# A change to a kernel

A Trainium2 kernel in raw Bass. Each change is traced through the code before it is run; then its result is given, and at the end why.

## The inputs

From the reference program:

~~~python
D_MODEL = 1024
BATCH = 1
SEQ = 512
DEPTH = 1
DEC_BATCH = 8
DEC_SEQ = 8
PAST_LEN = 4096
PAGE_SIZE = 128
CHUNK = 128
A_GROUPS = 4
A_WIDTH = 1024
A_GDIM = A_WIDTH // A_GROUPS
DN_HEADS = 8
DN_KDIM = 128
DN_VDIM = 128
DN_QK = DN_HEADS * DN_KDIM
DN_V = DN_HEADS * DN_VDIM
DN_CONV_CH = 2 * DN_QK + DN_V
CONV_W = 4
DN_CHUNK = 64
N_GROUPS = 4
EXP_PER_GROUP = 8
N_EXPERTS = N_GROUPS * EXP_PER_GROUP
TOP_K = 2
D_EXPERT = 256
N_MOD = 6
EPS = 1e-6
IN_SIZES = (A_WIDTH, A_WIDTH, DN_CONV_CH, DN_V, DN_HEADS, DN_HEADS, D_MODEL, D_MODEL)
IN_WIDTH = A_WIDTH * 2 + DN_CONV_CH + DN_V + DN_HEADS * 2 + D_MODEL * 2
kernel_name = 'hybrid_gmlp_gdn_hmoe_step'
~~~

The reference program's inputs, by name, type and shape:

~~~text
x_prompt: float32 [1, 512, 1024]
x_sample: float32 [8, 8, 1024]
c_prompt: float32 [1, 1024]
c_sample: float32 [8, 1024]
state_conv: float32 [1, 8, 3, 3072]
state_delta: float32 [1, 8, 8, 128, 128]
w_ada: float32 [1, 1024, 6144]
b_ada: float32 [1, 6144]
norm1: float32 [1, 1024]
norm2: float32 [1, 1024]
w_in: float32 [1, 1024, 8208]
conv_w: float32 [1, 4, 3072]
a_log: float32 [1, 8]
dt_bias: float32 [1, 8]
dn_norm: float32 [1, 128]
ln_v_w: float32 [1, 1024]
ln_v_b: float32 [1, 1024]
w_s: float32 [1, 4, 128, 128]
b_s: float32 [1, 4, 128]
w_pa: float32 [1, 1024, 1024]
w_pb: float32 [1, 1024, 1024]
w_o: float32 [1, 1024, 1024]
w_rg: float32 [1, 1024, 4]
b_rg: float32 [1, 4]
w_re: float32 [1, 1024, 32]
b_re: float32 [1, 32]
w_e_gate: float32 [1, 4, 8, 1024, 256]
w_e_up: float32 [1, 4, 8, 1024, 256]
w_e_down: float32 [1, 4, 8, 256, 1024]
final_norm: float32 [1024]
~~~

## The kernel

This version passes the check below. Parts that the changes do not touch are left out, as marked.

~~~python
import math
import numpy as np
import concourse.bass as bass
from concourse import mybir
from contextlib import ExitStack, contextmanager
F32 = mybir.dt.float32
BF16 = mybir.dt.bfloat16
I32 = mybir.dt.int32
U32 = mybir.dt.uint32
U16 = mybir.dt.uint16
ALU = mybir.AluOpType
ACT = mybir.ActivationFunctionType
AX = mybir.AxisListType
D = 1024
KC = D // 128
SEQ = 512
NB, NS = 8, 8
TOK = SEQ + NB * NS
HALF = TOK // 2
NT = 5
ROWS = [128] * 4 + [NB * NS]
# ... lines 22 to 24 left out
GW = 512
# ... lines 26 to 29 left out
def tile_cols(t):
    return slice(128 * t, 128 * t + ROWS[t])
def load_ada_half(sp, w_ada, i, h, to, arrived):
    for b in range(2):
        col = D * b + 512 * h
        sp.dma_start(to.rearrange("p (c b n) -> p c b n", c=4, b=2)[:, :, b],
                     w_ada[512 * i:512 * i + 512, col:col + 512].rearrange("(c p) n -> p c n", p=128)).then_inc(arrived, 16)
class Stream:
    def __init__(self, nc, ctx, ins):
        self.ring = ctx.enter_context(nc.sbuf_tensor("w_ring", [128, 2, KC, GW], F32))
# ... lines 40 to 42 left out
        def add(name, w, col, width=GW):
            self.at[name] = len(self.src)
            self.src.append((w[:, col:col + width].rearrange("(c p) n -> p c n", p=128), width))
        for name, col, n in (("zv", 1024, 2), ("zu", 0, 2)):
            for j in range(n):
                add(f"{name}{j}", w_in, col + GW * j)
        for j in (2, 3, 0, 1, 4, 5):
            add(f"qkv{j}", w_in, 2048 + GW * j)
        for j in range(2):
            add(f"zz{j}", w_in, 5120 + GW * j)
        for gate, col, w in (("ga", 6160, ins["w_pa"][0]), ("gb", 7184, ins["w_pb"][0])):
            for j in range(2):
                add(f"{gate}{j}", w_in, col + GW * j)
                add(f"{gate}p{j}", w, GW * j)
        add("o0", ins["w_o"][0], 0)
    def load(self, sp, n, free=None):
# ... lines 59 to 75 left out
    def sem(name):
        mine.append(nc.alloc_semaphore(name=name))
        return mine[-1]
# ... lines 79 to 92 left out
def build_ident(nc, m, step):
    g = nc.gpsimd
    step(g.memset(m.ident[:, :], 0.0))
    step(g.affine_select(out=m.ident[:, :], in_=m.ident[:, :], compare_op=ALU.not_equal, fill=1.0, base=0, pattern=[[-1, 128]],
# ... lines 97 to 99 left out
def build_constants(nc, m, step):
    g = nc.gpsimd
    def keep(ap, pattern, base, mult, op=ALU.is_ge, fill=0.0):
        step(g.affine_select(out=ap, in_=ap, compare_op=op, fill=fill, base=base, pattern=pattern,
# ... lines 104 to 116 left out
def phase_front(nc, m, ins, outs, st, psum):
    with ExitStack() as ctx:
        sb = lambda name, shape, dt=F32: ctx.enter_context(nc.sbuf_tensor(name, shape, dt))
        sem = ctx.enter_context(semaphores(nc))
        wada = sb("w_ada_slots", [128, 2, KC, GW])
        c9 = sb("c9", [9, D])
        cT = sb("cT", [128, KC, 32])
        bada = sb("bada", [128, 12, 128])
        mod = sb("mod", [128, 12, 128])
# ... lines 126 to 131 left out
        xt = sb("xt", [128, NT, D])
        T = nc.alloc_sbuf_tensor_at("zu_T", [128, 4, 4, HALF], F32, offset=xt_at)
        sq = sb("x_sq", [128, D])
        ss = sb("x_ss", [128, NT])
        rs = sb("x_rs", [128, NT])
        vn = sb("vn", [128, NT, D])
        lnw, lnb = sb("lnw", [128, D]), sb("lnb", [128, D])
# ... lines 139 to 145 left out
        rstd = sb("v_rstd", [128, NT])
# ... lines 147 to 149 left out
        S = nc.alloc_sbuf_tensor_at("zu_S", [128, 2, 4, 128], F32, offset=srow_at)
# ... lines 151 to 155 left out
        s1, xsq, xrs, xsc, xtr, xev = sem("pT_done"), sem("x_squared"), sem("x_rstd"), sem("x_scaled"), sem("x_tr"), sem("x_ev")
# ... lines 157 to 166 left out
        early, late = slice(0, HALF), slice(HALF, TOK)
# ... lines 168 to 173 left out
        def load_ada(sp, j):
            sp.dma_start(wada[:, j % 2], w_ada[:, GW * j:GW * j + GW].rearrange("(c p) n -> p c n", p=128)).then_inc(aslot[j % 2], 16)
        with nc.Block() as block:
            @block.sync
            def _(sp):
# ... lines 179 to 198 left out
                for q in range(4):
                    sp.dma_start(m.mod_dram.rearrange("r (j q c) -> q r j c", q=4, c=128)[q][:, 4:12],
                                 mod[32 * q:32 * q + 9, 4:12]).then_inc(modst, 16)
# ... lines 202 to 204 left out
            def _(pool):
# ... lines 206 to 213 left out
                g.memset(ss[:, :], 1.0).then_inc(init, 1)
# ... lines 215 to 217 left out
                for t in range(NT):
                    pool.wait_ge(xsq, t + 1)
                    q = rs[:, t:t + 1]
                    g.tensor_scalar(q, ss[:, t:t + 1], 1.0 / D, EPS, ALU.mult, ALU.add).then_inc(xstep, 1)
# ... lines 222 to 225 left out
                g.tensor_scalar(rstd[:, :], mv[:, :, 1], EPS, None, ALU.add).then_inc(rsd, 1)
                pool.wait_ge(rsd, 1)
                g.tensor_tensor(rstd[:, :], rstd[:, :], m.half[:, 0:NT], ALU.pow).then_inc(rsd, 1)
# ... lines 229 to 237 left out
            def _(act):
# ... lines 239 to 241 left out
                for t in range(4):
                    act.dma_start(xt[:, t, :], ins["x_prompt"][0, tile_cols(t), :]).then_inc(xloaded[t], 16)
                act.dma_start(xt[0:64, 4, :], ins["x_sample"].rearrange("b s d -> (b s) d")).then_inc(xloaded[4], 16)
# ... lines 245 to 250 left out
                for t in range(NT):
                    act.wait_ge(xloaded[t], 16)
                    if t:
                        act.wait_ge(xsq, t)
                    a.activation(sq[0:ROWS[t], :], xt[0:ROWS[t], t, :], ACT.Square, accum_out=ss[0:ROWS[t], t:t + 1]).then_inc(xsq, 1)
                    if t == 0:
                        act.wait_ge(init, 2)
                        for q in range(4):
                            act.dma_start(bada[32 * q:32 * q + 9, 0:4].rearrange("p (h k) c -> p h (k c)", h=2),
                                          ins["b_ada"][0, D * (q // 2):D * (q // 2) + D].rearrange("(h x n) -> x h n", h=2, x=2)[q % 2].partition_broadcast(9)).then_inc(bloaded, 16)
# ... lines 261 to 271 left out
                for i, (j, t) in enumerate(ZV_ORDER):
                    act.wait_ge(vmm, i + 1)
                    a.activation(vn[0:ROWS[t], t, GW * j:GW * j + GW], psum[zv_rows(j, t), zv_bank(i), :], ACT.Gelu).then_inc(vev, 1)
# ... lines 275 to 289 left out
                for i in range(PAIRS):
                    c = PLAIN + 2 * i
                    act.wait_ge(zmm, 7 * i + 1)
                    a.copy(m.aT[:, c, early], zu_bank(i, 0)).then_inc(p1d, 1)
# ... lines 294 to 297 left out
            def _(pe):
# ... lines 299 to 312 left out
                def mod_transposes(h):
                    pe.wait_ge(adaev, 2 * h + 2)
                    for k in (2 * h, 2 * h + 1):
                        last = te.transpose(psum[:, 6, 128 * k:128 * k + 128], mod[:, k, :], m.ident[:, :])
# ... lines 317 to 349 left out
                def zv_half(t, h):
                    if t == 2 and h == 0:
                        pe.wait_ge(xev, 5)
                    for c in range(4 * h, 4 * h + 4):
                        if t == 0:
                            pe.wait_ge(hod if c % 2 else hev, c // 2 + 1)
                        last = te.matmul(psum[:, zv_bank(t), :], m.hT[:, c, tile_cols(t)], zv0[:, c, :], start=c == 0, stop=c == KC - 1)
# ... lines 357 to 368 left out
                for i, (j, t) in enumerate(ZV_ORDER):
# ... lines 370 to 373 left out
                    elif i == 5:
# ... lines 375 to 377 left out
                        for c in range(KC):
                            for k, w in enumerate((zv0, zv1)):
                                last = te.matmul(psum[zv_rows(k, 4), k, :], m.hT[:, c, tile_cols(4)], w[:, c, :],
                                                 start=c == 0, stop=c == KC - 1, tile_position=(0, 64 * k))
                        last.then_inc(vmm, 2)
                    else:
                        pe.wait_ge(vev, i - 1)
                        for c in range(KC):
                            last = te.matmul(psum[:, zv_bank(i), :], m.hT[:, c, tile_cols(t)], zv1[:, c, :], start=c == 0, stop=c == KC - 1)
# ... lines 387 to 440 left out
                for c in range(KC):
# ... lines 442 to 444 left out
                    for t in range(4):
                        te.matmul(psum[:, c % 2, tile_cols(t)], vn[:, t, cs], wmT[:, c // 2, :], start=True, stop=True)
                    te.matmul(psum[:, 6 + c % 2, 0:64], vn[0:64, 4, cs], wmTn[:, c // 2, :], start=True, stop=True).then_inc(smm, 1)
            @block.vector
            def _(dve):
# ... lines 450 to 453 left out
                def add_bias(j):
                    bank = (4 if j < 9 else 6) + j % 2
                    dve.wait_ge(adamm, j + 1)
                    v.tensor_tensor(mod[:, j, :], psum[:, bank, 0:128], bada[:, j, :], ALU.add).then_inc(adaev, 1)
# ... lines 458 to 460 left out
                def keep_x(t):
                    dve.wait_ge(xtr, t + 1)
                    b = 2 + 2 * (t % 2)
                    v.tensor_copy(m.hT[:, :, tile_cols(t)].rearrange("p (a c) t -> p a c t", a=2),
# ... lines 465 to 479 left out
                def modulate(h):
                    ks, cs = slice(2 * h, 2 * h + 2), slice(4 * h, 4 * h + 4)
                    dve.wait_ge(adamm, 2 * h + 2)
                    v.tensor_tensor(mod[:, ks, :].rearrange("p m c -> p (m c)"), psum[:, 7, 256 * h:256 * h + 256],
# ... lines 484 to 536 left out
                def pair_sums(i):
                    c = PLAIN + 2 * i
                    a0, a1, b0, b1 = m.aT[:, c, early], m.aT[:, c, late], m.aT[:, c + 1, early], m.aT[:, c + 1, late]
# ... lines 540 to 567 left out
                for t in range(NT):
                    r = ROWS[t]
                    dve.wait_ge(vev, 7 + t if t < 4 else 6)
                    for j in range(2):
                        last = v.bn_stats(stats[0:r, t, j, :], vn[0:r, t, GW * j:GW * j + GW])
# ... lines 573 to 582 left out
                for t in range(NT):
                    r = ROWS[t]
                    v.tensor_scalar(vn[0:r, t, :], vn[0:r, t, :], mv[0:r, t, 0:1], rstd[0:r, t:t + 1],
# ... lines 586 to 625 left out
def phase_mid(nc, m, ins, outs, st, psum):
    with ExitStack() as ctx:
        sem = ctx.enter_context(semaphores(nc))
        two = lambda name: [sem(f"{name}_{g}") for g in range(2)]
        base, zz_base = m.mid_base, m.zz_base
        def at(name, shape, offset, dt=F32, start=None):
            return nc.alloc_sbuf_tensor_at(name, shape, dt, offset=(base if start is None else start) + offset)
# ... lines 633 to 712 left out
        qT = lambda t, hh: qkvT[:, hh, tile_cols(t)]
        kT = lambda t, hh: qkvT[:, H + hh, tile_cols(t)]
        vT = lambda t, hh: qkvT[:, 2 * H + hh, tile_cols(t)]
# ... lines 716 to 720 left out
        on_of = lambda t, g: qkvT[0:ROWS[t], hs(g), tile_cols(t)] if t < NEW else qkvT[0:64, hs(g), 0:128]
# ... lines 722 to 752 left out
        with nc.Block() as block:
# ... lines 754 to 818 left out
            def _(pool):
                p = nc.gpsimd
                p.memset(wba[:, :, :], 0.0).then_inc(init, 1)
                p.memset(m.ss[:, :, :], 1.0).then_inc(init, 1)
# ... lines 823 to 827 left out
                for q in range(4):
                    p.affine_select(out=sel[:, :], in_=sel[:, :], compare_op=ALU.not_equal, fill=1.0, base=-32 * q, pattern=[[-1, 16]],
# ... lines 830 to 839 left out
                def gates():
                    pool.wait_ge(qsq, 8)
                    pool.wait_ge(aprep, 8)
                    sk = m.ss[:, :, H:2 * H]
# ... lines 844 to 852 left out
                def scales():
                    pool.wait_ge(qsq, 16)
                    step(p.tensor_scalar(rr[:, :, H:2 * H], m.ss[:, :, 0:H], EPS, None, ALU.add))
# ... lines 856 to 907 left out
            def _(act):
# ... lines 909 to 922 left out
                def square(n):
# ... lines 924 to 926 left out
                    for t in range(4):
                        cs = slice(128 * t, 128 * t + 128)
                        a.activation(sqb[:, cs], psum[:, 4, cs], ACT.Square, accum_out=m.ss[:, t, CH[n]:CH[n] + 1])
                    a.activation(sqn[:, :], psum[0:64, 5, 0:128], ACT.Square, accum_out=m.ss[0:64, 4, CH[n]:CH[n] + 1]).then_inc(qsq, 1)
# ... lines 931 to 1081 left out
                def square_o(t):
                    for g in G2:
# ... lines 1084 to 1086 left out
                        a.activation(sq_of(t)[0:ROWS[t], hs(g)], on_of(t, g), ACT.Square).then_inc(sqd[g], 1)
# ... lines 1088 to 1113 left out
            def _(pe):
                te = nc.tensor
                def qk_transposes(n):
# ... lines 1117 to 1119 left out
                    for t in range(NT):
                        last = te.transpose(psum[0:ROWS[t], 4 + t // 4, 128 * (t % 4):128 * (t % 4) + 128], qkvT[:, CH[n], tile_cols(t)], m.ident[:, :])
# ... lines 1122 to 1135 left out
                def between(n):
# ... lines 1137 to 1144 left out
                    if n == 2:
                        pe.wait_ge(baev, 1)
                        pe.wait_ge(init, 10)
                        for t in range(NT):
                            last = te.matmul(psum[0:ROWS[t], 6, 16 * t:16 * t + 16], baT[:, tile_cols(t)], sel[:, :], start=True, stop=True)
# ... lines 1150 to 1436 left out
            def _(dve):
# ... lines 1438 to 1611 left out
                def gate(t):
                    rows = ROWS[t]
                    for g in G2:
                        dve.wait_ge(otr[g], t + 1)
                        z = zzT[:, hs(g), tile_cols(t)]
# ... lines 1617 to 1697 left out
ORDER = (0, 4, 1, 2, 3)
POS = {t: p for p, t in enumerate(ORDER)}
PROWS = [ROWS[t] for t in ORDER]
EARLY_POS = 3
# ... lines 1702 to 1708 left out
class Region:
    def __init__(self, nc, offset):
        self.nc, self.offset = nc, offset
    def __call__(self, name, shape, dt=F32):
        x = self.nc.alloc_sbuf_tensor_at(name, shape, dt, offset=self.offset)
        size = 2 if dt == BF16 else 4
        for n in shape[1:]:
            size *= n
        self.offset += -(-size // 32) * 32
        return x
def expert_memory(nc, m):
    ring = m.ring_base
    weights = lambda name, offset: nc.alloc_sbuf_tensor_at(name, [128, 2, 2, KC, DE], F32, offset=offset)
    rows = lambda name, offset: nc.alloc_sbuf_tensor_at(name, [128, 2, 2, D], F32, offset=offset)
    m.spare = (ring + 49152, ring + 83968)
    base = m.merge_base = m.q_base
    m.gu = [weights("w_gate_up0", ring + 51200), weights("w_gate_up1", ring + 16384),
            weights("w_gate_up2", base)]
    m.wd = [rows("w_down0", base + 32768), rows("w_down1", ring), rows("w_down2", base + 103616), rows("w_down3", base + 87232)]
    m.kept_rows = base
    m.y_base, m.gu_base = ring, ring + 51200
# ... lines 1730 to 1737 stand in the diff
        self.gmax, self.gsum, self.gx = small("gmax", [128, NT]), small("gsum", [128, NT]), small("gx", [128, NT, NG])
        self.gone, self.pen, self.mx = small("gone", [128, NT, NG]), small("pen", [128, NT, NG]), small("mx", [128, NT])
        self.mv, self.both = small("mv", [128, 2, NT]), small("both", [128, NT, NE], BF16)
        self.v = small("slot_value", [128, 2, NT])
        assert small.offset <= m.spare[0] + 2048
        self.em = Region(nc, m.spare[1] + 4096)("em", [128, NT, NE])
        keep = Region(nc, m.merge_base + 49152)
# ... lines 1745 to 1757 stand in the diff
        self.split = sem("r_parts")
        self.table_done, self.weight_logits = sem("table_done"), sem("r_weight_logits")
        self.n = 0
        self.strict, self.onesb, self.odd = m.rcb[:, 0:128], m.rcb[:, 128:256], m.rcb[:, 276:308]
        self.low = m.rcb[:, 256:266].rearrange("p (k t) -> p k t", k=2)
        self.high = m.rcb[:, 266:276].rearrange("p (k t) -> p k t", k=2)
def choose_experts(nc, dve, m, r, lo, hi, part):
    v = nc.vector
    n = hi - lo
    at = slice(lo, hi)
    def step(i):
        r.n += 1
        i.then_inc(r.step, 1)
        dve.wait_ge(r.step, r.n)
    bc = lambda x, k: x.unsqueeze(2).broadcast_to([128, n, k])
    tt = lambda out, a, b, op: step(v.tensor_tensor(out, a, b, op))
    glog, elog = m.logits[:, at, 0:NG], m.logits[:, at, NG:36].rearrange("p t (g e) -> p t g e", g=NG)
    gmax, gone, pen, mx, em = r.gmax[:, at], r.gone[:, at, :], r.pen[:, at, :], r.mx[:, at], r.em[:, at, :]
    def first_of(out, k):
        tt(out, out, m.rc[:, 0:k].unsqueeze(1).broadcast_to([128, n, k]), ALU.mult)
        step(v.tensor_reduce(mx, out, AX.X, ALU.max))
# ... lines 1779 to 1801 left out
    for x, part in enumerate((r.high, r.low)):
        for k in range(2):
            last = v.tensor_tensor(r.parts[:, x, k, at, :], r.onehot_step[:, k, at, :],
                                   part[:, k, at].unsqueeze(2).broadcast_to([128, hi - lo, NE // 2]), ALU.mult)
def slot_rows_of(nc, dve, m, r, lo, hi, counts):
    v = nc.vector
    at, n = slice(lo, hi), hi - lo
    def step(i):
        r.n += 1
        i.then_inc(r.step, 1)
        dve.wait_ge(r.step, r.n)
    dve.wait_ge(r.counted, 1 if lo == 0 else 2)
    for k in range(2):
        i = v.tensor_tensor(r.prod[:, k, at, :], r.one[:, k, at, :], counts.rearrange("p (t e) -> p t e", e=NE), ALU.mult)
        if k:
            step(i)
    for k in range(2):
        i = v.tensor_reduce(r.v[:, k, at], r.prod[:, k, at, :], AX.X, ALU.add)
        if k:
            step(i)
    for k in range(2):
# ... lines 1823 to 1828 stand in the diff
    sg = sb(18432, "gate_sig", [128, 4, TOK])
    tmp = sb(27648, "pair_sums", [128, 2, 4, HALF])
    Taz = m.Taz
    m.ints = sb(50688, "ints", [128, 128], I32)
    ss, rstd = sb(96256, "x2_ss", [128, NT + 1]), sb(96288, "x2_rstd", [128, NT])
    wr = Region(nc, m.spare[0])("w_router", [128, KC, 36])
    S = sb(51200, "S_weights", [128, 2, 3, 4, 128])
    Th = sb(63488, "T_h", [128, 3, 4, HALF])
    wo1 = sb(63488, "w_o_second", [128, KC, GW])
    modp = sb(79872, "mod_prompt", [128, 3, D])
    n2 = sb(92160, "norm2b", [128, D])
    junk = sb(18432, "x2_sq_out", [128, D], BF16)
    xs = sb(20480, "x2_step", [128, 2, GW])
    h2 = sb(24576, "h2", [128, 2, D])
    modn = sb(51200, "mod_new", [128, 3, D])
    h2T = Region(nc, m.spare[1])("h2T", [128, KC, 128])
    xld, mld, nld, rld = sem("x2_loaded"), sem("mod_loaded"), sem("mod_new_loaded"), sem("router_loaded")
    gev, mev, init = sem("gate_ev"), sem("m_ev"), sem("m_init")
    prod, win, sd, td, hd = sem("pair_mm"), sem("pair_sum"), sem("S_done"), sem("T_done"), sem("T_h_done")
    p1d = sem("p1_kept")
    omm, oev, x2d, sc2 = sem("o_mm"), sem("o_ev"), sem("x2_done"), sem("sc2_done")
# ... lines 1850 to 1857 stand in the diff
    first = st.at["ga0"]
    mod = lambda p: modn if ORDER[p] == 4 else modp
    PAIRS = 14
    tile_of = lambda i: i // 2 + 1
    gate = lambda i: tile_of(i) % 2 == 0
    gev_after = lambda i: 4 + 2 * sum(gate(k) for k in range(i + 1))
    mev_after = lambda i: sum((0 if gate(k) else 2 if tile_of(k) < 4 else 4) for k in range(i + 1))
    mixer = lambda q: m.aT if q < 4 else m.zzT
    half = token_half
# ... lines 1867 to 1872 stand in the diff
                sp.dma_start(wo1[:, :, :], ins["w_o"][0][:, GW:].rearrange("(c p) n -> p c n", p=128)).then_inc(o1ld, 16)
        sp.wait_ge(prod, 7 * PAIRS)
        load_gate_up(sp, m, ins, 0, (0, 1))
        sp.wait_ge(win, 7 * PAIRS)
        sp.wait_ge(mev, mev_after(PAIRS - 1))
        load_down(sp, m, ins, 0, (0, 1))
# ... lines 1879 to 1897 stand in the diff
        p.memset(m.logits[:, :, :], 0.0).then_inc(init, 1)
        n = [0]
        def step(i):
            n[0] += 1
            i.then_inc(rconst, 1)
            pool.wait_ge(rconst, n[0])
        route_constants(nc, m, step)
        pool.wait_ge(prod, 84)
        pool.dma_start(wr[:, :, 0:NG], ins["w_rg"][0].rearrange("(c p) n -> p c n", p=128)).then_inc(rld, 16)
        pool.dma_start(wr[:, :, NG:36], ins["w_re"][0].rearrange("(c p) n -> p c n", p=128)).then_inc(rld, 16)
        pool.dma_start(m.rbias[:, 0:NG], ins["b_rg"][0].partition_broadcast(128)).then_inc(rld, 16)
        pool.dma_start(m.rbias[:, NG:36], ins["b_re"][0].partition_broadcast(128)).then_inc(rld, 16)
        pool.wait_ge(prod, 7 * PAIRS)
        p.memset(r.ones[:, :], 1.0).then_inc(init, 1)
        for t in range(NT):
            pool.wait_ge(xsq, t + 1)
            q = rstd[:, t:t + 1]
            p.tensor_scalar(q, ss[:, t:t + 1], 1.0 / D, EPS, ALU.mult, ALU.add).then_inc(rsd, 1)
            pool.wait_ge(rsd, 2 * t + 1)
            if t == END:
                pool.wait_ge(xsq, NT + 1)
                p.tensor_scalar(q, ss[:, NT:NT + 1], 1.0 / D, q, ALU.mult, ALU.add).then_inc(rsd, 1)
                pool.wait_ge(rsd, 2 * t + 2)
# ... lines 1921 to 1929 stand in the diff
        w0 = st.ring[:, first % 2]
        for n in range(4):
            a.activation(sg[:, n, :].rearrange("p (a t) -> p a t", a=6), w0[:, 0:6, 128 * n:128 * n + 96], ACT.Sigmoid).then_inc(gev, 1)
        for i in range(PAIRS):
            j, u = i % 2, tmp[:, i % 2]
            act.wait_ge(prod, 7 * i + 1)
            if i >= 2:
                act.wait_ge(win, 7 * (i - 1))
                act.wait_ge(gev, gev_after(i - 2))
                act.wait_ge(mev, mev_after(i - 2))
            a.copy(u[:, 0, :], psum[:, 7 * i % 8, 0:HALF]).then_inc(p1d, 1)
            if not gate(i):
                continue
            act.wait_ge(mev, mev_after(i))
            act.wait_ge(win, 7 * i + 6)
            a.activation(sg[:, j, :].rearrange("p (a t) -> p a t", a=2), u[:, 0:2, :], ACT.Sigmoid).then_inc(gev, 1)
            act.wait_ge(win, 7 * i + 7)
            a.activation(sg[:, j + 2, :].rearrange("p (a t) -> p a t", a=2), u[:, 2:4, :], ACT.Sigmoid).then_inc(gev, 1)
        act.wait_ge(prod, 7 * PAIRS)
        for b in range(NB):
            act.dma_start(modn[NS * b:NS * b + NS], m.mod_dram[1 + b, 2 * D:5 * D].partition_broadcast(NS)).then_inc(nld, 16)
            act.dma_start(modn[64 + NS * b:64 + NS * b + NS, 0, :], m.mod_dram[1 + b, 2 * D:3 * D].partition_broadcast(NS)).then_inc(nld, 16)
        act.wait_ge(mev, mev_after(PAIRS - 1))
        act.wait_ge(init, 3)
        act.wait_ge(mld, 32)
        act.wait_ge(win, 7 * PAIRS)
        a.copy(h2[64:65, 1, :], modp[64:65, 1, :]).then_inc(shd, 1)
        def square(p):
            rows = PROWS[p]
# ... lines 1959 to 1970 stand in the diff
        def keep_h2T(p):
            rows = PROWS[p] + (PROWS[p] == 64)
            act.wait_ge(h2tr, p + 1)
            if p:
                act.wait_ge(lmm, p)
            a.copy(h2T[:, :, 0:rows].rearrange("p (a c) t -> p a c t", a=2),
                   psum[:, 4:6, :].rearrange("p a (c t) -> p a c t", t=128)[:, :, :, 0:rows]).then_inc(h2ev, 1)
        def keep_half(j):
            act.wait_ge(x4tr, j + 1)
            act.wait_ge(lmm, END)
            a.copy(h2T[:, 4 * j:4 * j + 4, :].rearrange("p c t -> p (c t)"), psum[:, 4 + j, :]).then_inc(h2ev, 1)
        square(0)
        for p in range(1, END):
            store_h2(p - 1)
            keep_h2T(p - 1)
            square(p)
        store_h2(END - 1)
        keep_h2T(END - 1)
# ... lines 1989 to 1995 stand in the diff
        te = nc.tensor
        def product(i, k, w, x):
            n = 7 * i + k
            if n >= 8 and (n - 8) % 7 == 0:
                pe.wait_ge(p1d, (n - 8) // 7 + 1)
            elif n >= 8:
                pe.wait_ge(win, 7 * ((n - 8) // 7) + (0, 2, 1, 5, 4, 6, 7)[(n - 8) % 7])
            for c in range(4):
                last = te.matmul(psum[:, n % 8, 0:HALF], w[:, c, :], x[:, c, :], start=c == 0, stop=c == 3)
            last.then_inc(prod, 1)
        for i in range(PAIRS):
            q, j = tile_of(i), i % 2
            if j == 0:
                w = st.wait(pe, first + q)
            X = m.hT if gate(i) else mixer(q)
            T = Th if gate(i) else Taz
            product(i, 0, w[:, 0:4, n0(j)], half(X, 0, 0))
            product(i, 1, w[:, 4:8, n0(j)], half(X, 1, 0))
            pe.wait_ge(sd, 4 * i + 4)
            if gate(i):
                pe.wait_ge(hd, 4)
# ... lines 2017 to 2027 left out
        def o_half(p, j, cs):
            tile, i = ORDER[p], 2 * p + j
            if i >= 4 and cs[0] == 0:
                pe.wait_ge(oev, i - 3)
            for c in cs:
                last = te.matmul(psum[:, i % 4, :], mT[:, c, tile_cols(tile)], wo[j][:, c, :], start=c == 0, stop=c == KC - 1)
            if cs[-1] == KC - 1:
                last.then_inc(omm, 1)
        def o_new(p):
            for c in range(KC):
                for j in range(2):
                    last = te.matmul(psum[64 * j:64 * j + 64, (2 * p + j) % 4, :], mT[:, c, tile_cols(4)], wo[j][:, c, :],
                                     start=c == 0, stop=c == KC - 1, tile_position=(0, 64 * j))
            last.then_inc(omm, 2)
        def h2_transposes(p):
            rows = PROWS[p] + (PROWS[p] == 64)
            pe.wait_ge(h2d, p + 1)
# ... lines 2045 to 2048 left out
            for c in range(KC):
                last = te.transpose(psum[:, 4 + c // 4, 128 * (c % 4):128 * (c % 4) + rows],
                                    h2[0:rows, p % 2, 128 * c:128 * c + 128], m.ident[0:rows, 0:rows])
            last.then_inc(h2tr, 1)
        def last_transposes(j):
            pe.wait_ge(xwd, j + 1)
            pe.wait_ge(h2ev, END)
            for c in range(4):
                last = te.transpose(psum[:, 4 + j, 128 * c:128 * c + 128], h2[:, END % 2, GW * j + 128 * c:GW * j + 128 * c + 128], m.ident[:, :])
            last.then_inc(x4tr, 1)
        def logits(p, cs=range(KC)):
            rows = PROWS[p] + (PROWS[p] == 64)
            pe.wait_ge(h2ev, p + 1 + cs[0] // 4)
            pe.wait_ge(rld, 64)
            if p >= 2:
                pe.wait_ge(ld, p - 1)
# ... lines 2065 to 2068 left out
        def constant_logits():
            pe.wait_ge(ld, 2)
# ... lines 2071 to 2094 left out
        def table(lo, hi):
            pe.wait_ge(r.hot, 1 if lo == 0 else 2)
            for p in range(lo, hi):
                rows = PROWS[p]
                for k in range(2):
                    for x in range(2):
                        last = te.matmul(psum[:, 2, 128:144], r.onehot_slot[0:rows, k, p, :], r.parts[0:rows, x, k, p, :],
                                         start=p == k == x == 0, stop=p == END and k == x == 1)
# ... lines 2103 to 2112 left out
        for p in range(2, NT):
# ... lines 2114 to 2120 left out
            if p == END:
# ... lines 2122 to 2124 left out
        logits(END, range(0, 4))
        table(0, EARLY_POS)
        last_transposes(1)
        logits(END, range(4, KC))
        late_counts()
        table(EARLY_POS, NT)
    def vector(dve):
# ... lines 2132 to 2180 left out
            c = 4 * (q // 2 % 2) + j
            if not gate(i):
                dve.wait_ge(gev, gev_after(i - 2) if i >= 2 else 4)
                dve.wait_ge(win, 7 * i + 6)
                v.tensor_tensor(t3(out(j)), u[:, 0:2, :], t3(sg[:, j, :]), ALU.mult).then_inc(mev, 1)
                k += 1
                if q > 4:
                    dve.wait_ge(mev, k)
                    v.tensor_tensor(mT[:, c, :], mT[:, c, :], sg[:, j, :], ALU.add).then_inc(mev, 1)
                    k += 1
            dve.wait_ge(prod, 7 * i + 7)
            dve.wait_ge(win, 7 * i + 5)
            v.tensor_tensor(u[:, 2, :], u[:, 2, :], p(6), ALU.add).then_inc(win, 1)
            if not gate(i):
                dve.wait_ge(win, 7 * i + 7)
                v.tensor_tensor(t3(out(j + 2)), u[:, 2:4, :], t3(sg[:, j + 2, :]), ALU.mult).then_inc(mev, 1)
                k += 1
                if q > 4:
                    dve.wait_ge(mev, k)
                    v.tensor_tensor(mT[:, c + 2, :], mT[:, c + 2, :], sg[:, j + 2, :], ALU.add).then_inc(mev, 1)
                    k += 1
# ... lines 2202 to 2220 stand in the diff
            dve.wait_ge(rsd, 2 * p + 2)
            if p >= 2:
# ... lines 2223 to 2229 stand in the diff
            cols = slice(GW * j, GW * j + GW)
            if j == 0:
# ... lines 2232 to 2238 stand in the diff
        dve.wait_ge(nld, 32 * NB)
        v.scalar_tensor_tensor(modn[0:64, 2, :], modn[0:64, 2, :], 1.0, n2[0:64, :], ALU.add, ALU.mult).then_inc(sc2, 1)
        dve.wait_ge(sc2, 2)
        residual(1, 0)
        residual(1, 1)
        add_logits(0)
        second_norm(1)
        residual(2, 0)
        add_logits(1)
        residual(2, 1)
        second_norm(2)
        residual(3, 0)
        dve.wait_ge(cmm, 1)
        v.tensor_copy(r.const[:, :], psum[:, 7, 64:100]).then_inc(cd, 1)
        add_logits(2)
        residual(3, 1)
        dve.wait_ge(ld, 3)
        choose_experts(nc, dve, m, r, 0, EARLY_POS, 0)
        second_norm(3)
        choose_experts(nc, dve, m, r, 0, EARLY_POS, 1)
        residual(END, 0)
        scaled(0)
        split_pairs(nc, dve, m, r, 0, EARLY_POS)
        add_logits(3)
        slot_rows_of(nc, dve, m, r, 0, EARLY_POS, psum[:, 2, 0:96])
        residual(END, 1)
        scaled(1)
        dve.wait_ge(rsd, 2 * END + 3)
        dve.wait_ge(x4tr, 2)
        h = h2[:, END % 2, :]
        v.scalar_tensor_tensor(h, h, rstd[:, END:], modp[:, 1, :], ALU.mult, ALU.add).then_inc(h2d, 1)
        dve.wait_ge(lmm, NT)
        dve.wait_ge(cd, 1)
        v.scalar_tensor_tensor(m.logits[:, END, :], psum[:, 6 + END % 2, 0:36], rstd[:, END:], r.const[:, :], ALU.mult, ALU.add).then_inc(ld, 1)
        dve.wait_ge(ld, NT)
        choose_experts(nc, dve, m, r, EARLY_POS, NT, 0)
        choose_experts(nc, dve, m, r, EARLY_POS, NT, 1)
        split_pairs(nc, dve, m, r, EARLY_POS, NT)
        slot_rows_of(nc, dve, m, r, EARLY_POS, NT, psum[:, 3, 0:64])
# ... lines 2278 to 2284 left out
    return dict(sync=sync, gpsimd=gpsimd, scalar=scalar, tensor=tensor, vector=vector)
def route_constants(nc, m, step):
    p = nc.gpsimd
    ints = m.ints
    step(p.iota(ints[:, 0:128], pattern=[[1, 128]], base=0, channel_multiplier=0))
# ... lines 2290 to 2293 left out
    step(p.affine_select(out=m.rcb[:, 0:128], in_=m.rcb[:, 0:128], compare_op=ALU.is_gt, fill=0.0, base=0,
                         pattern=[[1, 128]], channel_multiplier=-1))
    step(p.iota(ints[:, 0:10], pattern=[[-1, 2], [0, NT]], base=256, channel_multiplier=-2))
    step(p.tensor_copy(m.rcb[:, 256:266], ints[:, 0:10]))
    step(p.iota(ints[:, 0:10], pattern=[[0, 2], [-256, NT]], base=2304, channel_multiplier=0))
    step(p.tensor_copy(m.rcb[:, 266:276], ints[:, 0:10]))
    high = m.rcb[:, 266:276].rearrange("p (k t) -> p k t", k=2)
    for q in range(2):
        step(p.memset(high[:, :, q], 256.0 * (8 - ORDER[q])))
# ... lines 2303 to 2307 left out
def expert_programs(nc, m, ins, psum, sem):
    sb = Region(nc, m.merge_base + 49152)
    ac = sb("act", [128, 2, DE])
    sb = Region(nc, m.merge_base + 51200)
    xg = sb("x_gathered", [128, 2, D])
    xT, aT = sb("xT", [128, 2, KC, 128]), sb("actT", [128, 2, 2, 128])
    m.y_last = Region(nc, m.spare[1])("y_last", [128, D])
    wide = Region(nc, sb.offset)
    slot_rows, ovc = wide("slot_rows", [128, 2 * NT, 128]), wide("ovc", [128, OVER_BLOCKS, NE])
    yo = sb("y_block", [128, 2, D])
    assert wide.offset <= sb.offset
    sg = Region(nc, m.spare[0])("silu_gate", [128, 2, DE])
# ... lines 2320 to 2332 left out
    h2d, h2tr, h2st, ld = (m.merged[n] for n in ("h2d", "h2tr", "h2st", "ld"))
# ... lines 2334 to 2339 left out
    assert sb.offset <= m.merge_base + 87232
# ... lines 2341 to 2348 left out
    def all_steps(eng, run, after=lambda hi: None):
        run(0, FIXED)
        eng.wait_ge(overd, 1)
        n = eng.value_load(m.over[0:1, OVER_BLOCKS:OVER_BLOCKS + 1], min_val=0, max_val=OVER_BLOCKS)
        with eng.If(n > 0):
            run(FIXED, STEPS)
            after(STEPS)
            eng.nop()
        with eng.Else():
            after(FIXED)
            eng.nop()
    def sync(sp):
        sp.wait_ge(gth[0], 16)
        load_gate_up_of(sp, m, ins, 2, 1, 5)
        load_down_of(sp, m, ins, 3, 0, 6)
# ... lines 2364 to 2369 left out
            return tuple(sp.value_load(m.over[0:1, at + u:at + u + 1], min_val=0, max_val=NE - 1) for u in range(1 if pair == LONE else 2))
        def run(lo, hi):
            for s in range(lo - WD_BUFS if lo else 0, hi):
                g, d = s + GU_BUFS, s + WD_BUFS
                if g == GU_BUFS:
                    sp.wait_ge(first_half_used, 1)
                    load_gate_up_half(sp, m, ins, g, experts(g), 0)
                    sp.wait_ge(gmm, s + 1)
                    load_gate_up_half(sp, m, ins, g, experts(g), 1)
                elif max(lo, GU_BUFS) <= g < hi:
                    sp.wait_ge(gmm, s + 1)
                    load_gate_up(sp, m, ins, g, experts(g))
                if s == 1:
                    sp.wait_ge(constd, 1)
                    load_down_of(sp, m, ins, 3, 1, 7)
                if max(lo, WD_BUFS) <= d < hi:
                    sp.wait_ge(dmm, s + 1)
                    load_down(sp, m, ins, d, experts(d))
            sp.wait_ge(gmm, hi if lo else hi - 2)
        all_steps(sp, run)
    def gpsimd(pool):
# ... lines 2391 to 2396 stand in the diff
                pool.wait_ge(xtr, s - 1)
            p.indirect_dma_start(out=xg[:, s % 2, :], out_offset=None, in_=m.h2_dram[:, :],
                                 in_offset=bass.IndirectOffsetOnAxis(ap=m.toks[:, block_pair(s):block_pair(s) + 1], axis=0),
                                 bounds_check=last_tok, oob_is_err=False).then_inc(gth[s % 2], 16)
        def scatter(s):
            pool.wait_ge(yev, s + 1)
            p.indirect_dma_start(out=m.y_dram[:, :], out_offset=bass.IndirectOffsetOnAxis(ap=m.pairs[:, block_pair(s):block_pair(s) + 1], axis=0),
                                 in_=yo[:, s % 2, :], in_offset=None,
                                 bounds_check=last_pair, oob_is_err=False).then_inc(sct[s % 2], 16)
        def run(lo, hi):
            pool.wait_ge(r.table_done, 2)
            gather(lo)
            gather(lo + 1)
            if lo == 0:
                p.memset(m.y_last[:, :], 0.0).then_inc(ps, 1)
                pool.wait_ge(ps, 1)
                c = block_pair(LAST)
                p.indirect_dma_start(out=m.y_dram[:, :], out_offset=bass.IndirectOffsetOnAxis(ap=m.pairs[:, c:c + 1], axis=0),
                                     in_=m.y_last[:, :], in_offset=None,
                                     bounds_check=last_pair, oob_is_err=False).then_inc(zeroed, 16)
            for s in range(lo, hi):
# ... lines 2418 to 2452 left out
    def tensor(pe):
# ... lines 2454 to 2498 left out
        def over_tables():
            pe.wait_ge(over_hot, 1)
            for i in range(2 * NT):
                n = PROWS[i % NT]
# ... lines 2503 to 2619 left out
    return dict(sync=sync, gpsimd=gpsimd, scalar=scalar, tensor=tensor, vector=vector)
# ... lines 2621 to 2648 left out
def load_down_of(sp, m, ins, s, u, e):
    w = ins["w_e_down"][0].rearrange("g e (p c) d -> (g e) p c d", p=128)
    sp.dma_start(m.wd[s % WD_BUFS][:, u], w[e]).then_inc(m.wd_loaded[s % WD_BUFS], 16)
def load_down(sp, m, ins, s, experts):
    parts = 2 // len(experts)
    for u, e in enumerate(experts):
        w = ins["w_e_down"][0].rearrange("g e (p c) d -> (g e) p c d", p=128)
        for h in range(parts):
            cs = slice(2 // parts * h, 2 // parts * (h + 1))
            sp.dma_start(m.wd[s % WD_BUFS][:, u, cs], w[e][:, cs]).then_inc(m.wd_loaded[s % WD_BUFS], 16)
def final_programs(nc, m, ins, outs, psum, sem):
    sb = Region(nc, m.kept_rows)
    x2 = sb("x2_again", [128, NT, D])
    gp, gn, fn = sb("g2_prompt", [128, D]), sb("g2_new", [64, D]), sb("final_norm_b", [128, D])
    y = [Region(nc, m.gu_base + 8192 * t if t < 4 else m.y_base)(f"y_pairs{t}", [128, 2, D]) for t in range(NT)]
    sb = Region(nc, m.merge_base + 103616)
    diag = sb("diag_weight", [128, NT, 2, 128])
    yg = sb("y_gated", [128, 2, D])
    sb = Region(nc, m.merge_base + 87232)
    sq, y_last_g = sb("fin_sq", [128, D]), sb("y_last_gated", [128, D])
    EARLY = 2
    ss, rs = m.fin_ss, sb("fin_rs", [128, NT])
# ... lines 2671 to 2675 left out
    x = lambda t: x2[0:ROWS[t], t, :]
    out = lambda t: y[t][0:ROWS[t], 0, :]
    banks = lambda t: slice(2 * (0, 1, 3, 2, 0)[t], 2 * (0, 1, 3, 2, 0)[t] + 2)
    def sync(sp):
        def load_x(t, to):
            sp.dma_start(x2[0:ROWS[t], t, :], m.x2_dram[tile_cols(t), :]).then_inc(to, 16)
# ... lines 2682 to 2684 left out
        sp.dma_start(gp[:, :], m.mod_dram[0, 5 * D:].partition_broadcast(128)).then_inc(gpld, 16)
        for t in range(EARLY):
            load_x(t, x2ld)
        for b in range(NB):
            sp.dma_start(gn[NS * b:NS * b + NS], m.mod_dram[1 + b, 5 * D:].partition_broadcast(NS)).then_inc(g2ld, 16)
# ... lines 2690 to 2692 left out
        load_x(2, x2late[2 - EARLY])
        sp.dma_start(fn[:, :], ins["final_norm"].partition_broadcast(128)).then_inc(g2ld, 16)
        load_y(3)
        load_x(3, x2late[3 - EARLY])
        load_y(4)
        load_x(4, x2late[4 - EARLY])
        for t in range(NT):
            sp.wait_ge(fo, t + 1)
            dst = outs["y_prompt"][0, tile_cols(t), :] if t < 4 else outs["y_sample"].rearrange("b s d -> (b s) d")
            sp.dma_start(dst, out(t)).then_inc(m.y_stored, 16)
        sp.wait_ge(m.y_stored, 16 * NT)
    def gpsimd(pool):
        p = nc.gpsimd
        for t in range(NT):
            q = rs[:, t:t + 1]
            pool.wait_ge(fq, t + 1)
            p.tensor_scalar(q, ss[:, t:t + 1], 1.0 / D, EPS, ALU.mult, ALU.add).then_inc(fr, 1)
            pool.wait_ge(fr, 2 * t + 1)
            p.tensor_tensor(q, q, m.half[:, 0:1], ALU.pow).then_inc(fr, 1)
    def scalar(act):
# ... lines 2713 to 2717 left out
        for t in range(NT):
# ... lines 2719 to 2721 left out
            a.activation(sq[0:ROWS[t], :], x(t), ACT.Square, accum_out=ss[0:ROWS[t], t:t + 1]).then_inc(fq, 1)
    def tensor(pe):
        te = nc.tensor
        pe.wait_ge(dg, 1)
        for t in range(NT):
            r = ROWS[t]
            if t < EARLY:
                pe.wait_ge(lg, 1)
                for hf in range(2):
                    last = te.matmul(psum[:, banks(t).start + hf, :], m.rows_of[:, tile_cols(t)], y_last_g[:, 512 * hf:512 * hf + 512],
# ... lines 2732 to 2742 left out
            for hf in range(2):
                last = te.matmul(acc[:, hf, :], m.rows_of[:, tile_cols(t)], m.y_last[:, 512 * hf:512 * hf + 512], start=False, stop=True)
            last.then_inc(ysum, 1)
    def vector(dve):
# ... lines 2747 to 2758 left out
        def early(t):
# ... lines 2760 to 2767 left out
        for t in range(NT):
            r = ROWS[t]
            if t < EARLY:
                early(t)
# ... lines 2772 to 2785 left out
    return dict(sync=sync, gpsimd=gpsimd, scalar=scalar, tensor=tensor, vector=vector)
def phase_tail(nc, m, ins, outs, st, psum):
    with ExitStack() as ctx:
        sem = ctx.enter_context(semaphores(nc))
# ... lines 2790 to 2811 left out
def program(nc, ins, outs):
    ctx = ExitStack()
    with ctx:
        m = Mem()
        sb = lambda name, shape, dt=F32: ctx.enter_context(nc.sbuf_tensor(name, shape, dt))
        m.mod_dram = nc.dram_tensor("mod_scratch", (9, 6 * D), F32, kind="Internal").ap()
        m.h2_dram, m.x2_dram = (nc.dram_tensor(n, (TOK, D), F32, kind="Internal").ap() for n in ("h2_scratch", "x2_scratch"))
# ... lines 2819 to 2821 left out
        m.y_dram = nc.dram_tensor("pair_scratch", (2 * TOK, D), F32, kind="Internal").ap()
# ... lines 2823 to 2832 left out
        with ExitStack() as mixers:
# ... lines 2834 to 2844 left out
            m.ss = msb("ss_qk", [128, NT, 16])
# ... lines 2846 to 2854 left out
_OUTS = [("y_prompt", (1, SEQ, D)), ("y_sample", (NB, NS, D)), ("conv_prompt", (1, 1, HIST, 3 * D)),
         ("conv_sample", (1, NB, HIST, 3 * D)), ("delta_prompt", (1, 1, H, 128, 128)),
         ("delta_sample", (1, NB, H, 128, 128)), ("chunk_v_sample", (1, NB, NS, D))]
# ... lines 2858 to 2862 left out
    ins = {name: nc.dram_tensor(name, a.shape, mybir.dt.from_np(a.dtype), kind="ExternalInput").ap()
           for name, a in arrays.items()}
# ... lines 2865 to 2868 left out
~~~

## The check

Each version is built for the chip and then run in the instruction-level simulator with its race detector on. The run must end, and the outputs must be finite and agree with the reference within bounds. A version can fail by a data race, a semaphore race, a deadlock, NaN or inf, wrong values, a read of memory that it has not written, or a refusal by the build. The simulator fills memory that was never written with NaN and refuses most reads of bytes that still belong to an earlier tile.

## Change 1, to the kernel above

~~~diff
--- before.py
+++ after.py
@@ -1730,8 +1730,9 @@
     tail = Region(nc, base + 96448)
     m.iota, m.rc, m.rcb = tail("iota", [128, 128]), tail("route_const", [128, ROUTE_CONST]), tail("route_const_bf", [128, 312], BF16)
     m.slots = tail("slot_numbers", [128, 128])
-    assert tail.offset <= base + 99520
-    m.x2 = Region(nc, base + 99520)("x2", [128, NT, D])
+    m.routing_tail = tail.offset
+    early, late = Region(nc, base + 99520), Region(nc, base + 51200)
+    m.x2 = [(early if p < EARLY_POS else late)(f"x2_{p}", [128, D]) for p in range(NT)]
 class Routing:
     def __init__(self, nc, m, sem):
         small = Region(nc, m.spare[0] + 1152)
@@ -1745,13 +1746,14 @@
         self.ones, self.const = keep("ones_row", [128, 128]), keep("logit_const", [128, 36])
         self.one = keep("one", [128, 2, NT, NE])
         assert keep.offset <= m.merge_base + 51200
-        work = Region(nc, m.merge_base + 51200)
+        work = Region(nc, m.merge_base + 59392)
         self.prod = work("prod", [128, 2, NT, NE])
         self.onehot_slot = work("onehot_slot", [128, 2, NT, 128], BF16)
+        assert work.offset <= m.merge_base + 63488
+        work = Region(nc, m.routing_tail)
         self.parts = work("pair_parts", [128, 2, 2, NT, NE // 2], BF16)
-        assert work.offset <= m.merge_base + 59392
-        work = Region(nc, m.merge_base + 59392)
         self.onehot_step = work("onehot_step", [128, 2, NT, NE // 2], BF16)
+        assert work.offset <= m.merge_base + 99520
         self.count = Region(nc, m.spare[1] + 4096)("count_u", [128, NE], U32)
         self.step, self.chosen, self.counted, self.hot, self.tabled = (sem(n) for n in (
             "r_dve", "r_chosen", "r_counted", "r_onehot", "r_tabled"))
@@ -1823,6 +1825,10 @@
         for p in range(lo, hi):
             last = v.tensor_scalar(r.onehot_slot[:, k, p, :], m.slots[:, :], r.v[:, k, p:p + 1], None, ALU.is_equal)
     last.then_inc(r.hot, 1)
+def load_x(eng, ins, m, p):
+    if ORDER[p] == 4:
+        return eng.dma_start(m.x2[p][0:64, :], ins["x_sample"].rearrange("b s d -> (b s) d"))
+    return eng.dma_start(m.x2[p][:, :], ins["x_prompt"][0, tile_cols(ORDER[p]), :])
 def merge_programs(nc, m, ins, st, psum, sem):
     sb = lambda offset, name, shape, dt=F32: Region(nc, m.merge_base + offset)(name, shape, dt)
     mT = sb(0, "mT", [128, KC, TOK])
@@ -1850,8 +1856,9 @@
     xsq, rsd, hsc, h2d, h2tr, h2ev, h2st = (sem(n) for n in ("x2_sq", "x2_rs", "h2_scaled", "h2_done", "h2_tr", "h2T_done", "h2_stored0"))
     h2st = [h2st, sem("h2_stored1")]
     lmm, ld, o1ld, rconst = sem("logit_mm"), sem("logit_done"), sem("w_o_second_loaded"), sem("route_consts")
-    x2st = sem("x2_stored")
-    m.merged = dict(h2d=h2d, h2tr=h2tr, h2st=h2st, ld=ld, x2st=x2st)
+    x2st, x2st_late = sem("x2_stored"), sem("x2_stored_late")
+    m.merged = dict(h2d=h2d, h2tr=h2tr, h2st=h2st, ld=ld, x2st=x2st, x2st_late=x2st_late)
+    xlate = [sem(f"x2_loaded{p}") for p in range(EARLY_POS, NT)]
     xwd, x4tr, shd, cmm, cd = sem("last_tile_scaled"), sem("last_tile_tr"), sem("shift_row"), sem("const_mm"), sem("const_done")
     r = m.routing = Routing(nc, m, sem)
     END = NT - 1
@@ -1867,6 +1874,7 @@
     n0, n1 = (lambda j: slice(128 * j, 128 * j + 128)), (lambda j: slice(256 + 128 * j, 384 + 128 * j))
     def sync(sp):
         st.load(sp, first + 2, (gev, 4))
+        load_down_of(sp, m, ins, 2, 1, 5)
         for q in range(1, 7):
             st.load(sp, first + 2 + q, (prod, 14 * q))
             if q == 6:
@@ -1879,19 +1887,23 @@
         load_gate_up(sp, m, ins, 1, (2, 3))
         for p, t in enumerate(ORDER[:END]):
             sp.wait_ge(x2d, 2 * p + 2)
-            sp.dma_start(m.x2_dram[tile_cols(t), :], m.x2[0:ROWS[t], t, :]).then_inc(x2st, 16)
+            sp.dma_start(m.x2_dram[tile_cols(t), :], m.x2[p][0:ROWS[t], :]).then_inc(x2st if p < EARLY_POS else x2st_late, 16)
+            if p == 1:
+                sp.wait_ge(h2d, 2)
+                for late in range(EARLY_POS, NT):
+                    load_x(sp, ins, m, late).then_inc(xlate[late - EARLY_POS], 16)
+            if p == EARLY_POS - 1:
+                sp.wait_ge(h2d, EARLY_POS)
+                sp.wait_ge(x2st, 16 * EARLY_POS)
+                load_down_of(sp, m, ins, 2, 0, 4)
         sp.wait_ge(omm, 10)
-        load_down(sp, m, ins, 1, (2, 3))
         load_gate_up_of(sp, m, ins, 2, 0, 4)
-        sp.wait_ge(xwd, 2)
-        sp.wait_ge(xsq, NT + 1)
-        sp.wait_ge(x2st, 16 * NT)
-        load_down(sp, m, ins, 2, (4, 5))
         sp.wait_ge(h2d, NT)
         sp.wait_ge(h2tr, END)
         sp.wait_ge(x4tr, 2)
         sp.wait_ge(h2st[0], 48)
         sp.wait_ge(h2st[1], 32)
+        load_down(sp, m, ins, 1, (2, 3))
     def gpsimd(pool):
         p = nc.gpsimd
         p.memset(ss[:, :], 1.0).then_inc(init, 1)
@@ -1921,9 +1933,8 @@
             p.tensor_tensor(q, q, m.half[:, 0:1], ALU.pow).then_inc(rsd, 1)
     def scalar(act):
         a = nc.scalar
-        for t in range(4):
-            act.dma_start(m.x2[:, t, :], ins["x_prompt"][0, tile_cols(t), :]).then_inc(xld, 16)
-        act.dma_start(m.x2[0:64, 4, :], ins["x_sample"].rearrange("b s d -> (b s) d")).then_inc(xld, 16)
+        for p in range(EARLY_POS):
+            load_x(act, ins, m, p).then_inc(xld, 16)
         act.wait_ge(m.delta0_late, 32)
         act.dma_start(modp[:, :, :], m.mod_dram[0, 2 * D:5 * D].partition_broadcast(128)).then_inc(mld, 16)
         act.dma_start(n2[:, :], ins["norm2"][0].partition_broadcast(128)).then_inc(mld, 16)
@@ -1959,12 +1970,12 @@
             act.wait_ge(x2d, 2 * p + 2)
             if p:
                 act.wait_ge(xsq, p)
-            a.activation(junk[0:rows, :], m.x2[0:rows, ORDER[p], :], ACT.Square, accum_out=ss[0:rows, p:p + 1]).then_inc(xsq, 1)
+            a.activation(junk[0:rows, :], m.x2[p][0:rows, :], ACT.Square, accum_out=ss[0:rows, p:p + 1]).then_inc(xsq, 1)
         def square_half(j):
             cols = slice(GW * j, GW * j + GW)
             act.wait_ge(x2d, 2 * END + j + 1)
             act.wait_ge(xsq, END + j)
-            a.activation(junk[:, cols], m.x2[:, ORDER[END], cols], ACT.Square, accum_out=ss[:, END + j:END + j + 1]).then_inc(xsq, 1)
+            a.activation(junk[:, cols], m.x2[END][:, cols], ACT.Square, accum_out=ss[:, END + j:END + j + 1]).then_inc(xsq, 1)
         def store_h2(p):
             act.wait_ge(h2d, p + 1)
             act.dma_start(m.h2_dram[tile_cols(ORDER[p]), :], h2[0:PROWS[p], p % 2, :]).then_inc(h2st[p % 2], 16)
@@ -1989,7 +2000,7 @@
         square_half(0)
         keep_half(0)
         square_half(1)
-        act.dma_start(m.x2_dram[tile_cols(ORDER[END]), :], m.x2[:, ORDER[END], :]).then_inc(x2st, 16)
+        act.dma_start(m.x2_dram[tile_cols(ORDER[END]), :], m.x2[END][:, :]).then_inc(x2st_late, 16)
         keep_half(1)
         store_h2(END)
     def tensor(pe):
@@ -2202,19 +2213,21 @@
         dve.wait_ge(mld, 32)
         v.scalar_tensor_tensor(modp[:, 2, :], modp[:, 2, :], 1.0, n2[:, :], ALU.add, ALU.mult).then_inc(sc2, 1)
         dve.wait_ge(sc2, 1)
-        dve.wait_ge(xld, 80)
+        dve.wait_ge(xld, 16 * EARLY_POS)
         dve.wait_ge(init, 2)
         def add_logits(p):
             rows = PROWS[p] + (PROWS[p] == 64)
             dve.wait_ge(lmm, p + 1)
             v.tensor_tensor(m.logits[0:rows, p, :], psum[0:rows, 6 + p % 2, 0:36], m.rbias[0:rows, :], ALU.add).then_inc(ld, 1)
         def residual(p, j):
-            i, tile, rows = 2 * p + j, ORDER[p], PROWS[p]
+            i, rows = 2 * p + j, PROWS[p]
             dve.wait_ge(omm, i + 1)
+            if p >= EARLY_POS and j == 0:
+                dve.wait_ge(xlate[p - EARLY_POS], 16)
             part = slice(0, 128) if rows == 128 else slice(64 * j, 64 * j + 64)
             v.tensor_tensor(xs[0:rows, j, :], psum[part, i % 4, :], mod(p)[part, 0, GW * j:GW * j + GW], ALU.mult).then_inc(oev, 1)
             dve.wait_ge(oev, i + 1)
-            x = m.x2[0:rows, tile, GW * j:GW * j + GW]
+            x = m.x2[p][0:rows, GW * j:GW * j + GW]
             v.tensor_tensor(x, x, xs[0:rows, j, :], ALU.add).then_inc(x2d, 1)
         def second_norm(p):
             rows = PROWS[p]
@@ -2223,7 +2236,7 @@
                 dve.wait_ge(h2tr, p - 1)
                 dve.wait_ge(h2st[p % 2], 16 * (p // 2))
             h = h2[0:rows, p % 2, :]
-            v.scalar_tensor_tensor(h, m.x2[0:rows, ORDER[p], :], rstd[0:rows, p:p + 1], mod(p)[0:rows, 2, :], ALU.mult, ALU.mult).then_inc(hsc, 1)
+            v.scalar_tensor_tensor(h, m.x2[p][0:rows, :], rstd[0:rows, p:p + 1], mod(p)[0:rows, 2, :], ALU.mult, ALU.mult).then_inc(hsc, 1)
             dve.wait_ge(hsc, p + 1)
             v.tensor_tensor(h, h, mod(p)[0:rows, 1, :], ALU.add).then_inc(h2d, 1)
         def scaled(j):
@@ -2232,7 +2245,7 @@
                 dve.wait_ge(h2tr, END - 1)
                 dve.wait_ge(h2st[END % 2], 16 * (END // 2))
             dve.wait_ge(x2d, 2 * END + j + 1)
-            v.tensor_tensor(h2[:, END % 2, cols], m.x2[:, ORDER[END], cols], modp[:, 2, cols], ALU.mult).then_inc(xwd, 1)
+            v.tensor_tensor(h2[:, END % 2, cols], m.x2[END][:, cols], modp[:, 2, cols], ALU.mult).then_inc(xwd, 1)
         residual(0, 0)
         residual(0, 1)
         second_norm(0)
@@ -2391,6 +2404,7 @@
         p = nc.gpsimd
         pool.wait_ge(h2st[0], 48)
         pool.wait_ge(h2st[1], 32)
+        pool.wait_ge(m.merged["x2st_late"], 16 * (NT - EARLY_POS))
         last_tok, last_pair = p.to_reg(TOK - 1), p.to_reg(2 * TOK - 1)
         def gather(s):
             if s >= 2:
~~~

### Trace

**Step 1. Hunks in order.**
- Memory: `m.x2` becomes five [128, D] tensors. p=0..2 start at base+99520, and p=3,4 start at base+51200. `m.routing_tail` is kept.
- Routing: `prod` and `onehot_slot` move to base+59392. `parts` and `onehot_step` move to the tail.
- `load_x` is new.
- Semaphores: `x2st_late` and two `xlate` are added.
- sync: wd2 half u=1 loads early and u=0 loads after p=2. Late x loads are issued at p=1. The wd1 load moves to the end, and three waits go.
- scalar: three x loads remain there. `m.x2` is indexed by position, and the last store counts on `x2st_late`.
- vector: `xld` is awaited to 48, and `xlate` is awaited for p≥3.
- expert gpsimd: a wait on `x2st_late` for 32 is added.

**Step 2. Early x2 bytes (offsets from base).** Each tensor takes 4096 bytes. x2_0 is 99520..103616, x2_1 is 103616..107712 and x2_2 is 107712..111808. wd2 is [128,2,2,D] F32, 16384 bytes at 103616, so u=0 is 103616..111808 and u=1 is 111808..120000. The u=1 half meets no x2 tensor.

**Step 3. Is u=1 free when `load_down_of(sp, m, ins, 2, 1, 5)` is issued?** The old x2 covered 99520..120000, and the old scalar program loaded it as its first instructions with no wait. Those bytes therefore had no earlier tenant still live at the start of this program. The new load comes later still, behind the `(gev, 4)` ring load. No printed merge buffer reaches 111808. The index order also holds: the old pair (4,5) put expert 4 in u=0 and 5 in u=1, and so do the new calls. `wd_loaded[2]` still gains 16+16.

**Step 4. wd2 u=0 over x2_1 and x2_2.** At p=2 sync waits `h2d` 3 and `x2st` 48. `h2d` reaches 3 after `second_norm(2)`, which waited on `rsd`, which gpsimd raised after `xsq` 3, so square(0..2) have read. `x2st` gets exactly three stores (p=0,1,2), and 48 is its full total, as the Trainium skill's DMA page asks for data to be complete. The load is behind every reader of both tensors.

**Step 5. Late x2 over `modn`.** `modn` at 51200 has three rows of 4096: [0] 51200..55296, [1] 55296..59392, [2] 59392..63488. x2_3 covers [0] and x2_4 covers [1]. Does anything still read `modn` when they load? Only ORDER[1]=4 uses it. `residual(1,0)` and `residual(1,1)` read [0], each followed by `dve.wait_ge(oev, i + 1)`. `second_norm(1)` reads [2], waits `hsc`, then reads [1] and raises `h2d` to 2. Sync does `sp.wait_ge(h2d, 2)` before both `load_x`. The 16 `modn` DMAs were awaited in full by `dve.wait_ge(nld, 32 * NB)` = 256. The copy into `h2[64:65, 1, :]` reads `modp`, not `modn`. The overwrite is ordered against both reads and writes.

**Step 6. Do the late tiles arrive before use, and is there a cycle?** p=3 is ORDER 2 and p=4 is ORDER 3, both prompt tiles of 128 rows. `residual(3,0)` waits `xlate[0]` 16 and `residual(4,0)` waits `xlate[1]` 16, and j=1 follows on the same engine. Sync needs `x2d` 4 and `h2d` 2, both made before `residual(3,0)`. The p=2 block needs `h2d` 3, made by `second_norm(2)`, also before it. Then p=3 waits `x2d` 8. There is no cycle. For p<3, `xld` 48 is three full loads; x2_1 holds 64 rows and is read in 64 only.

**Step 7. Routing scratch at 59392.** `prod` is 2·5·32·4 = 1280 and `onehot_slot` is 2·5·128·2 = 2560, ending at 63232, below 63488. It overlays `modn[2]`, whose reader `second_norm(1)` precedes `slot_rows_of` on VectorE with waits between. In the expert phase `xT` begins at 59392. It is filled from gathered rows, and the gather waits `r.table_done` 2. The printed code does not show who raises that, but the old `onehot_slot` lay under `xg` and rested on that same count before the gather. `prod` is consumed before `r.hot`. The new overlap is no earlier than the old one.

**Step 8. Tail size.** From 96448: iota 512, `rcb` 624 rounded to 640, slots 512, parts 2·2·5·16·2 = 640, onehot_step 320. The limit of 99520 leaves 3072−2624 = 448 bytes, so `ROUTE_CONST` may be at most 112 columns. Its value is in left-out lines; the printed use is `m.rc[:, 0:k]` with k as group or expert count, so 32 columns are plainly enough for that use. The total cannot be formed. The tail lies inside wd3 u=1 (95424..103616), which loads only after `constd`, beyond the gather that follows `table`. Whether the left-out overflow code reads `parts` is not shown; its old bytes lay under `xg`, so the move shortens nothing visible.

**Step 9. `xg` over late x2.** `xg` is 51200..59392, exactly x2_3 and x2_4. The gather waits `h2st` 48 and 32. The last h2 store follows `h2d` 5, which follows `rsd` 2·END+3, hence `xsq` 6 and both squares; the `scaled` reads come earlier on VectorE. The two DRAM stores read them too, one on sync for p=3 and one on scalar for p=4. The new `pool.wait_ge(m.merged["x2st_late"], 16 * (NT - EARLY_POS))` = 32 awaits both in full. The gather has no live reader under it.

**Step 10. The removed `sp.wait_ge(x2st, 16 * NT)`.** Final `load_x` on sync reads `x2_dram` for tiles 2 and 3, and issue order on a queue would not protect it. Expert sync opens with `sp.wait_ge(gth[0], 16)`; that gather was issued after gpsimd's wait on `x2st_late`. The chain store → gpsimd → gather → sync covers it. `xwd` and `xsq` waits guarded only the old whole wd2 load, now replaced by step 4. A left-out reader of `m.merged["x2st"]` at 80 would hang, as that count now stops at 48; none is printed.

**Step 11. wd1 and the rest.** wd1 is ring..ring+16384. It was loadable after `omm` 10 and is now later, after waits that VectorE, TensorE and scalar meet without it. gu2 u=0 still follows `omm` 10. All compute operands keep engine, dtype and partition range. Three added semaphores are few, though the total in use is not shown.

**Step 12. Weighing.** No printed access is left unordered. The riskiest new one is the load of late x over `modn`, closed by `sp.wait_ge(h2d, 2)`; next is the gather over the late tiles, closed by the `x2st_late` wait. Remaining doubt sits in `ROUTE_CONST` and any left-out user of `x2st`. The forecast is a pass.

Verdict before the run: it passes the check (chance of passing: 83 in 100).

### Result

The version passed the check. It also gave the right result on a Trainium2 chip.

## Why change 1 passed

A near version failed with a semaphore race:

~~~text
SemaphoreRace: Activation (I-6787) increments semaphore 146:x2_stored from 64 to 80 and is not ordered after SP (I-5683)'s wait for it >= 48, which can be met by SP (I-5680) (incremented it to 48) and also by this update: on hardware the wait may pass after either.
~~~

From that version to this one:

~~~diff
--- before.py
+++ after.py
@@ -1857,6 +1857,6 @@
     h2st = [h2st, sem("h2_stored1")]
     lmm, ld, o1ld, rconst = sem("logit_mm"), sem("logit_done"), sem("w_o_second_loaded"), sem("route_consts")
-    x2st = sem("x2_stored")
-    m.merged = dict(h2d=h2d, h2tr=h2tr, h2st=h2st, ld=ld, x2st=x2st)
+    x2st, x2st_late = sem("x2_stored"), sem("x2_stored_late")
+    m.merged = dict(h2d=h2d, h2tr=h2tr, h2st=h2st, ld=ld, x2st=x2st, x2st_late=x2st_late)
     xlate = [sem(f"x2_loaded{p}") for p in range(EARLY_POS, NT)]
     xwd, x4tr, shd, cmm, cd = sem("last_tile_scaled"), sem("last_tile_tr"), sem("shift_row"), sem("const_mm"), sem("const_done")
@@ -1888,5 +1888,5 @@
         for p, t in enumerate(ORDER[:END]):
             sp.wait_ge(x2d, 2 * p + 2)
-            sp.dma_start(m.x2_dram[tile_cols(t), :], m.x2[p][0:ROWS[t], :]).then_inc(x2st, 16)
+            sp.dma_start(m.x2_dram[tile_cols(t), :], m.x2[p][0:ROWS[t], :]).then_inc(x2st if p < EARLY_POS else x2st_late, 16)
             if p == 1:
                 sp.wait_ge(h2d, 2)
@@ -2001,5 +2001,5 @@
         keep_half(0)
         square_half(1)
-        act.dma_start(m.x2_dram[tile_cols(ORDER[END]), :], m.x2[END][:, :]).then_inc(x2st, 16)
+        act.dma_start(m.x2_dram[tile_cols(ORDER[END]), :], m.x2[END][:, :]).then_inc(x2st_late, 16)
         keep_half(1)
         store_h2(END)
@@ -2405,5 +2405,5 @@
         pool.wait_ge(h2st[0], 48)
         pool.wait_ge(h2st[1], 32)
-        pool.wait_ge(m.merged["x2st"], 16 * NT)
+        pool.wait_ge(m.merged["x2st_late"], 16 * (NT - EARLY_POS))
         last_tok, last_pair = p.to_reg(TOK - 1), p.to_reg(2 * TOK - 1)
         def gather(s):
~~~

The likeliest break is the early load of `w_down2` half 0 over `x2_1` and `x2_2`. It rests on `sp.wait_ge(x2st, 16 * EARLY_POS)`: both tiles' stores must have finished reading them.

With `x2st if p < EARLY_POS else x2st_late`, `x2st` receives exactly three stores, all from SP, so 48 is its total and means all three landed.

The near version kept a single `x2st`. Its message says that SP's wait for 48 can be met by SP I-5680 and also by Activation I-6787, which takes the count from 64 to 80 and is not ordered after the wait. The code shows why: the late x loads are issued at `p == 1`, so nothing holds the last tile's chain and its Activation store behind that wait, or behind the completion of the three stores it counts. The Trainium skill's DMA page gives the rule: a shared semaphore can be filled by another DMA's early completions, and only the full count shows that the data landed.

The final counter is also met only at its total: `x2st_late` gets one SP and one Activation store, and `pool.wait_ge(m.merged["x2st_late"], 16 * (NT - EARLY_POS))` waits for 32 before the gather overwrites both late tiles.

`sp.wait_ge(h2d, 2)` keeps the late loads behind the reads of `modn`.

The trace in hindsight. The forecast was right. Step 4 decided it: "`x2st` gets exactly three stores (p=0,1,2), and 48 is its full total". Step 9 did the same for `x2st_late` at 32. The trace never named what a single counter would have allowed, though its counts exclude it. Recounted: 16 `modn` DMAs give 256; the routing scratch ends at 63232; the tail leaves 448 bytes, or 112 columns. The result settles the two open doubts: `ROUTE_CONST` fits the assertion, and no left-out wait for 80 on `x2st` hangs. Steps 7, 8, 10 and 11 leaned in part on left-out lines: who raises `table_done`, the value of `ROUTE_CONST`, the overflow code, readers of `x2st`, and the semaphore total.

To carry over. When a wait for a final DMA count is moved to a partial count so that a buffer can be reused earlier, list every DMA on any queue that increments that semaphore, and check that the increment of each one outside the awaited group is ordered after the wait or after the increments that the wait counts.
